# A change to a kernel

A Trainium2 kernel in raw Bass. Each change is traced through the code before it is run; then its result is given, and at the end why.

## The inputs

From the reference program:

~~~python
D_MODEL = 1024
BATCH = 1
SEQ = 256
DEPTH = 2
GRID_W = 64
NA_HEADS = 8
NA_HEAD_DIM = 64
NA_WIDTH = NA_HEADS * NA_HEAD_DIM
NA_WIN_ROWS = 8
NA_WIN_COLS = 16
NA_COL_BLOCK = NA_WIN_COLS
NA_KEY_COL_BLOCK = 2 * NA_WIN_COLS
DIFF_HEADS = 4
DIFF_HEAD_DIM = 64
DIFF_QK_WIDTH = DIFF_HEADS * 2 * DIFF_HEAD_DIM
DIFF_V_WIDTH = DIFF_HEADS * 2 * DIFF_HEAD_DIM
MLA_HEADS = 8
MLA_NOPE_DIM = 64
MLA_ROPE_DIM = 32
MLA_V_DIM = 64
MLA_Q_RANK = 384
MLA_KV_RANK = 256
MLA_WIDTH = MLA_HEADS * MLA_V_DIM
N_BRANCH = 3
BRANCH_WIDTH = 512
D_IN = 3 * NA_WIDTH + 2 * DIFF_QK_WIDTH + DIFF_V_WIDTH + MLA_Q_RANK + MLA_KV_RANK + MLA_ROPE_DIM + N_BRANCH * D_MODEL
D_FF = -(-8 * D_MODEL // (3 * 256)) * 256
ROPE_THETA = 500000.0
DIFF_ROT_DIM = DIFF_HEAD_DIM // 4
Q_BLOCK = 128
DN_ALPHA = (2 * DEPTH) ** 0.25
DN_BETA = (8 * DEPTH) ** -0.25
LN_EPS = 1e-5
RMS_EPS = 1e-6
CHUNK = 128
N_HEADS = 8
N_KV_HEADS = 2
HEAD_DIM = 64
GQA_GROUP = N_HEADS // N_KV_HEADS
SG_HEADS = 8
CONV_W = 3
def setup_inputs(seed=0):
    out = dict(first_inputs(seed))
    for name, value in second_inputs(seed + 1).items():
        if name != "x":
            out[name + "_2"] = value
    return out
def setup_inputs(seed=0):
    import zlib
    import numpy as np
    out = dict(_drawn_inputs(seed))
    spreads = {}
    factors = {'b_gate': 8.0,
     'na_rpb': 8.0,
     'diff_subln_g': 8.0,
     'mla_q_norm_g': 8.0,
     'mla_kv_norm_g': 8.0,
     'w_mla_qb': 3.157,
     'k_norm_g_2': 2.686,
     'sg_norm_g_2': 3.865,
     'conv_b_2': 3.826}
    for name, (base, spread) in spreads.items():
        noise = np.random.default_rng([zlib.crc32(name.encode()), seed]).standard_normal(out[name].shape)
        drawn = base * np.exp(spread * noise) if base else spread * noise
        out[name] = __import__('jax').numpy.asarray(drawn.astype(out[name].dtype))
    for name, factor in factors.items():
        out[name] = (out[name] * factor).astype(out[name].dtype)
    return out
~~~

## The kernel

This version passes the check below. Parts that the changes do not touch are left out, as marked.

~~~python
from contextlib import ExitStack
from collections import defaultdict, namedtuple
from itertools import chain
import math
import concourse.bass as bass
from concourse import mybir
F32 = mybir.dt.float32
F32R = mybir.dt.float32r
BF16 = mybir.dt.bfloat16
ALU = mybir.AluOpType
ACT = mybir.ActivationFunctionType
AX = mybir.AxisListType
P = 128
S = 256
D = 1024
DEPTH = 2
RING = 3
PIECE = 2048
# ... lines 19 to 21 left out
NA_W, DIFF_W = 1536, 1536
MLA_Q, MLA_KV, MLA_R = 384, 256, 32
MLA_COL = NA_W + DIFF_W
PROJ = MLA_COL + MLA_Q + MLA_KV + MLA_R
# ... lines 26 to 29 left out
C = NA_W
# ... lines 31 to 62 left out
Kernel = namedtuple("Kernel", "nc t out m s raws free size first after call bank halves seen")
# ... lines 64 to 66 left out
    def up(self, name, n=1):
        self[name] += n
        return self[name]
def ffn_names(b, L):
    seq = [((b, L, "up", 0), (PIECE, PIECE))]
    for c in range(1, NSTEP):
        seq += [((b, L, "up", c), (PIECE, PIECE)), ((b, L, "dn", c - 1), (PIECE,))]
    return seq + [((b, L, "dn", NSTEP - 1), (PIECE,))]
def gemm_names():
    seq = []
    for L in range(DEPTH):
        seq += [((1, L, "n", j), (PIECE, PIECE)) for j in range(3)]
        seq += [((1, L, "d", j), (PIECE, PIECE)) for j in range(2)]
# ... lines 80 to 88 stand in the diff
        seq += [((1, L, "b", 2, j), (PIECE,)) for j in range(2)]
        seq += [((1, L, "w", j), (PIECE, PIECE)) for j in range(2)]
        seq += ffn_names(1, L)
    for L in range(DEPTH):
        seq += [((2, L, "in", j), (4 * w, 4 * w)) for j, w in enumerate((512, 256, 512, 512))]
        seq += [((2, L, "wo", i), (PIECE, PIECE)) for i in range(2)]
        seq += ffn_names(2, L)
    return seq
def spread(ap, shape, axis=1):
    return ap.unsqueeze(axis).broadcast_to(shape)
def build(nc, t, out):
    first, after, call, size = {}, {}, {}, []
# ... lines 101 to 105 left out
        ps = ctx.enter_context(nc.psum_tensor("ps", [P, 8, 512], F32))
# ... lines 107 to 119 left out
def sync_program(k):
    SP, t, m, s = k.nc.sync, k.t, k.m, k.s
    n = Count()
    def load_piece(src, kts, width, src2=None):
# ... lines 124 to 151 left out
        kt = 0
# ... lines 153 to 159 left out
    def out_of_psum(name):
        for th in range(2):
            bank, nth = k.bank[name, th]
            SP.wait_ge(k.free[bank], nth)
    SP.dma_start(m.x[:], t["x"][0].rearrange("(h p) c -> p h c", p=P)).then_inc(s.x_in, 16)
    for dst, src in ((m.ident[:], t["ident"]), (m.rope[:], t["rope"].rearrange("(h p) c -> p h c", p=P))):
        SP.dma_start(dst, src).then_inc(s.par, 16)
    for L in range(DEPTH):
        w1 = t["w_in"][L].rearrange("(k p) n -> p k n", p=P)
        def load_cols(c0, width):
            for kt in (0, 4):
                load_piece(w1[:, kt:kt + 4, c0:c0 + width], 4, width)
        def load_block(w, kts, c0, width):
            load_piece(w.rearrange("(k p) n -> p k n", p=P)[:, kts[0]:kts[1], c0:c0 + width], kts[1] - kts[0], width)
        def load_gates(i):
            for j in range(2):
                load_cols(PROJ + i * D + j * 512, 512)
        def load_branch(i):
            for j in range(2):
                load_block(t["w_branch"][L, i], (0, 4), j * 512, 512)
        for j in range(5):
            load_cols(j * 512, 512)
        load_cols(MLA_COL, MLA_Q)
# ... lines 183 to 193 stand in the diff
        load_gates(1)
        load_branch(1)
        load_gates(2)
        load_branch(2)
        for j in range(2):
            for kt in (0, 4):
                load_block(t["w_out"][L], (kt, kt + 4), j * 512, 512)
        for j in range(2):
            out_of_psum((1, L, "g", 2, j))
        SP.dma_start(m.vec[:, 0:D], t["ln1_g"][L:L + 1, :].broadcast_to([P, D])).then_inc(s.ln_in, 16)
        SP.dma_start(m.vec[:, D:2 * D], t["ln1_b"][L:L + 1, :].broadcast_to([P, D])).then_inc(s.ln_in, 16)
        load_ffn(t["w_ffn_in"], t["w_ffn_out"], L)
        SP.wait_ge(s.normed, 8 * L + 8)
        SP.dma_start(m.vec[:, 0:D], t["ln_g"][L + 1:L + 2, :].broadcast_to([P, D])).then_inc(s.vec, 16)
        SP.dma_start(m.vec[:, D:2 * D], t["ln_b"][L + 1:L + 2, :].broadcast_to([P, D])).then_inc(s.vec, 16)
    load_parameters(0)
    for L in range(DEPTH):
        w2 = t["w_in_2"][L].rearrange("(k p) n -> p k n", p=P)
        for c0, width in ((0, 512), (512, 256), (768, 512), (1280, 512)):
            for kt in (0, 4):
                load_piece(w2[:, kt:kt + 4, c0:c0 + width], 4, width)
# ... lines 215 to 218 left out
        SP.dma_start(m.vec[:, 0:D], t["ffn_norm_g_2"][L:L + 1, :].broadcast_to([P, D])).then_inc(s.ffn_in, 16)
# ... lines 220 to 228 left out
def pool_program(k):
    PO, t, m, s = k.nc.gpsimd, k.t, k.m, k.s
    n = Count()
    def rsqrt(dst, hv, mul, eps):
        PO.wait_ge(s.moments, n.up("moments"))
        PO.tensor_scalar(dst, dst, mul, eps, ALU.mult, ALU.add).then_inc(s.pool_step, 1)
        PO.wait_ge(s.pool_step, n.up("step"))
        PO.tensor_tensor(dst, dst, hv, ALU.pow).then_inc(s.rstd, 1)
    def rsqrt_moment(th):
        PO.wait_ge(s.moments, n.up("moments"))
        dst = m.small[:, th:th + 1]
        PO.tensor_scalar(dst, m.mv[:, th, 1:2], 1.0, LN_EPS, ALU.mult, ALU.add).then_inc(s.pool_step, 1)
        PO.wait_ge(s.pool_step, n.up("step"))
        PO.tensor_tensor(dst, dst, m.half[:, 0:1], ALU.pow).then_inc(s.rstd, 1)
# ... lines 243 to 245 left out
    for th in range(2):
# ... lines 247 to 250 left out
    for L in range(DEPTH):
        PO.dma_start(m.pcol[:, 0:6], t["pcol1"][L]).then_inc(s.lay, 16)
        PO.dma_start(m.lamc[:], t["lamc"][L:L + 1, :].broadcast_to([P, 2])).then_inc(s.lay, 16)
        PO.dma_start(m.gate[:, 0, 0:256], t["lam"][L:L + 1, :].broadcast_to([P, 256])).then_inc(s.lay, 16)
# ... lines 255 to 257 left out
        PO.dma_start(m.vec[:], t["b_gate"][L:L + 1, 0:2 * D].broadcast_to([P, 2 * D])).then_inc(s.gate_b, 16)
# ... lines 259 to 267 left out
    for L in range(DEPTH):
        for th in range(2):
            rsqrt(*rows(th, 1), 1.0 / D, RMS_EPS)
        PO.wait_ge(s.moments, n.up("moments"))
        ssq = m.small[:, 32:52].rearrange("p (t h) -> p t h", t=2)
        PO.tensor_scalar(ssq, ssq, 1.0 / 64, RMS_EPS, ALU.mult, ALU.add).then_inc(s.pool_step, 1)
        PO.wait_ge(s.pool_step, n.up("step"))
        PO.tensor_tensor(ssq[:, 0, :], ssq[:, 0, :], m.half[:, 0:10], ALU.pow)
        PO.tensor_tensor(ssq[:, 1, :], ssq[:, 1, :], m.half[:, 0:10], ALU.pow).then_inc(s.rstd, 1)
# ... lines 277 to 279 left out
        for th in range(2):
            rsqrt(*rows(28 + th, 1), 1.0 / D, RMS_EPS)
def tensor_program(k):
    PE, m, s = k.nc.tensor, k.m, k.s
    ps = m.ps
    n = Count()
    def gemm(name, kts, outs, width, stat, first=True, last=True, kt0=0, toff=0, turn=None):
# ... lines 287 to 292 left out
        for th in range(2):
            kt = kt0
            if turn:
                PE.wait_ge(s.turn_lo, n["turn_lo"])
# ... lines 297 to 321 left out
    xT, aT, bT = (m.xTh, m.xTl), (m.aTh, m.aTl), (m.bTh, m.bTl)
# ... lines 323 to 328 left out
        for kt in range(4):
# ... lines 330 to 338 left out
    def turn_blocks(src, nkt, bank0):
        for b in range((nkt + 1) // 2):
            bank = ps[:, bank0 + b, :].rearrange("p (k s) -> p k s", k=2)
            for kt in range(2 * b, min(2 * b + 2, nkt)):
                for th in range(2):
                    mm = PE.transpose(bank[:, kt % 2, th * P:(th + 1) * P], src(kt, th), m.ident[:])
            mm.then_inc(s.turned, 1)
    def chunk(name, kts, width, stat, toff=0, before=None):
        i0, c = k.first[name], n.up("chunks")
        for th in range(2):
# ... lines 349 to 376 left out
    def mark(point):
        k.seen[point] = (n["pieces"], len(k.halves))
    def out_of_psum(name):
        for th in range(2):
            bank, nth = k.bank[name, th]
            PE.wait_ge(k.free[bank], nth)
    def filler(stage, steps, share):
        def fill(*point, rest=False):
            taken = 0
            while rest or taken < share:
                width = next(steps, None)
                if width is None:
                    break
                taken += width
            mark(stage + point)
        return fill
    def turn_pair(g0, g, q, kk):
        if g0 + g:
            PE.wait_ge(s.qk_out, g0 + g)
        for j, c in enumerate((q, kk)):
            for th in range(2):
                mm = PE.transpose(ps[:, 6, j * S + th * P:j * S + (th + 1) * P], m.proj[:, th, c:c + P], m.ident[:])
        mm.then_inc(s.qk_turned, 1)
    def score_pair(g0, h0, g):
        PE.wait_ge(s.qk_out, g0 + g + 1)
        if h0 + g:
            PE.wait_ge(s.exped, h0 + 2 * g)
        for th in range(2):
# ... lines 405 to 410 left out
    def turn_probs(p0, i, buf):
        PE.wait_ge(s.probs_in, p0 + i + 1)
        if p0 + i:
            PE.wait_ge(s.probs_out, p0 + i)
        b = ps[:, 5, :].rearrange("p (k s) -> p k s", k=2)
        for kt in range(2):
# ... lines 417 to 419 left out
    def mix_pair(p0, m0, g, v):
        PE.wait_ge(s.probs_out, p0 + 2 * g + 2)
        if m0 + g:
            PE.wait_ge(s.pair_out, m0 + g)
        for kt in range(2):
# ... lines 425 to 430 left out
    def attention(heads, pair, qcol, kcol, dk, vcol, dv, out_bank, begin=None, fill=None, free_out=None):
        per = 2 if pair else 1
        w = P if pair else dk
        g0, h0 = n.up("groups", heads // per) - heads // per, n.up("heads", heads) - heads
        r0 = n.up("rows", heads) - heads
        def turn_qk(g):
            b = ps[0:w, 3, :]
            if g:
                PE.wait_ge(s.qk_out, g0 + g)
# ... lines 440 to 443 left out
        def score(h):
            g = h // per
            lo = 64 * (h % 2) if pair else 0
            PE.wait_ge(s.qk_out, g0 + g + 1)
            if h >= 3:
                PE.wait_ge(s.exped, h0 + h - 2)
# ... lines 450 to 454 left out
        def turn_prob(h):
            b = ps[:, 4, :].rearrange("p (k s) -> p k s", k=2)
            PE.wait_ge(s.exped, h0 + h + 1)
# ... lines 458 to 488 left out
        def up(c, turn=None):
            gemm((b, L, "up", c), (4, 4), wide((0, 1), 2 * FC), 2 * FC, xT, turn=turn)
# ... lines 491 to 508 left out
    for L in range(DEPTH):
        def cols(*name):
            return chunk((1, L, *name), (4, 4), 512, xT)
        def branch(i, j, stat, before=None):
            return chunk((1, L, "b", i, j), (4,), 512, stat, before=before)
        turn = turn_normed(x_cols)
        turn(0)
        def x_ready(th, kt):
            if (th, kt) in ((0, 0), (1, 0)):
                PE.wait_ge(s.turn_lo, n["turn_lo"])
            if (th, kt) == (0, 6):
                turn(1)
        for width in chunk((1, L, "n", 0), (4, 4), 512, xT, before=x_ready):
            pass
        mark((1, L, "n", 0))
        for width in cols("n", 1):
            pass
        mark((1, L, "n", 1))
        g0, h0 = n.up("groups", 4) - 4, n.up("heads", 8) - 8
        p0, m0 = n.up("probs", 8) - 8, n.up("pairs", 4) - 4
        fill = filler((1, L, "na"), chain(cols("n", 2), cols("d", 0), cols("d", 1), chunk((1, L, "lq"), (4, 4), MLA_Q, xT),
                                          chunk((1, L, "lkv"), (4, 4), MLA_KV + MLA_R, xT), cols("d", 2)), 2200)
        out_of_psum((1, L, "n", 0))
        out_of_psum((1, L, "n", 1))
        turn_pair(g0, 0, 0, 512)
        fill(0, 0)
        for g in range(5):
            if g < 4:
                score_pair(g0, h0, g)
            if g < 3:
                turn_pair(g0, g + 1, P * (g + 1), 512 + P * (g + 1))
            fill(g, 1)
            if g:
                turn_probs(p0, 2 * g - 2, (2 * g - 2) % 4)
            fill(g, 2)
            if g:
                turn_probs(p0, 2 * g - 1, (2 * g - 1) % 4)
            fill(g, 3)
            if g == 1:
                out_of_psum((1, L, "n", 2))
# ... lines 549 to 560 stand in the diff
            if (th, kt) == (0, 0):
                PE.wait_ge(s.turn_lo, latents)
        def pairs_ready(m0):
            def ready(th, kt):
# ... lines 565 to 578 stand in the diff
                PE.wait_ge(s.turn_lo, latents)
            if g < 4:
                score_pair(g0, h0, g)
# ... lines 582 to 590 stand in the diff
                PE.wait_ge(s.probs_out, p0 + g)
                PE.wait_ge(s.pair_out, m_na + 4)
                if y0 + g - 1:
                    PE.wait_ge(s.heads_out, y0 + g - 1)
                for th in range(2):
                    for kt in range(2):
                        mm = PE.matmul(ps[:, 7, ((g - 1) % 2 * 2 + th) * P:((g - 1) % 2 * 2 + th + 1) * P],
# ... lines 598 to 619 stand in the diff
                for th in range(2):
                    mm = PE.transpose(ps[0:96, 6, j * S + th * P:j * S + (th + 1) * P], m.proj[:, th, c:c + 96], m.ident[:])
# ... lines 622 to 629 stand in the diff
                for h in (2 * g, 2 * g + 1):
                    PE.wait_ge(s.qk_out, g0 + h + 1)
                    PE.wait_ge(s.exped, h0 + 2 * g)
                    for th in range(2):
                        mm = PE.matmul(ps[:, 3 + h % 2, th * S:(th + 1) * S], m.qk[0:96, h % 2, th * P:(th + 1) * P],
                                       m.qk[0:96, h % 2, S:2 * S], start=True, stop=True)
                    mm.then_inc(s.scored, 1)
            if g < 3:
                turn_latent(2 * g + 2)
            fill(g, 1)
            if g:
                turn_probs(p0, 2 * g - 2, (2 * g - 2) % 4)
            fill(g, 2)
            if g < 3:
                turn_latent(2 * g + 3)
            if g:
                turn_probs(p0, 2 * g - 1, (2 * g - 1) % 4)
            fill(g, 3)
            if g:
                mix_pair(p0, m0, g - 1, 1536)
        fill(5, 0, rest=True)
        for width in branch(2, 0, aT, pairs_ready(m0)):
# ... lines 652 to 661 left out
        for width in branch(2, 1, aT, half_way):
# ... lines 663 to 666 left out
        def merged_ready(th, kt):
            if (th, kt) == (0, 0):
                PE.wait_ge(s.turn_lo, turned[0])
            if (th, kt) == (0, 4):
                turned.append(turn_merged(1, 1))
                PE.wait_ge(s.turn_lo, turned[2])
            if (th, kt) == (1, 0):
                PE.wait_ge(s.turn_lo, turned[3])
        for width in chunk((1, L, "w", 0), (4, 4), 512, xT, before=merged_ready):
            pass
        mark((1, L, "w", 3))
        for i, width in enumerate(cols("w", 1)):
# ... lines 679 to 691 left out
    for L in range(DEPTH):
# ... lines 693 to 701 left out
        PE.wait_ge(s.rotated, 2 * DEPTH + 2 * L + 2)
# ... lines 703 to 716 left out
        PE.wait_ge(s.exped, n["heads"])
# ... lines 718 to 721 left out
        PE.wait_ge(s.turn_lo, n["turn_lo"])
# ... lines 723 to 736 left out
def scalar_program(k):
    AC, t, m, s = k.nc.scalar, k.t, k.m, k.s
    ps = m.ps
# ... lines 740 to 750 left out
    def turn_hi_quarter(th, n4, scale=1.0):
# ... lines 752 to 763 left out
    def evict(name, th):
        L, kind = name[1:3]
        bank, nth = k.bank[name, th]
        o, free = ps[:, bank, :], k.free[bank]
        if kind in ("n", "d"):
            c0 = name[3] * 512 + (C if kind == "d" else 0)
            wait_sum(name, th)
            AC.activation(m.proj[:, th, c0:c0 + 512], o, ACT.Copy).then_inc(free, 1)
        if kind in ("lq", "lkv"):
            c0, width, rank, col = (MLA_COL, MLA_Q, MLA_Q, 24) if kind == "lq" else (MLA_COL + MLA_Q, MLA_KV + MLA_R, MLA_KV, 26)
            wait_sum(name, th)
            q = AC.activation(m.gate[:, th, 512:512 + rank], o[:, 0:rank], ACT.Square, accum_out=m.small[:, col + th:col + th + 1])
            if th:
                q.then_inc(s.moments, 1)
            AC.activation(m.proj[:, th, c0:c0 + width], o[:, 0:width], ACT.Copy).then_inc(free, 1)
        if kind == "g":
            g = m.gate[:, th, (name[3] > 0) * D + name[4] * 512:(name[3] > 0) * D + name[4] * 512 + 512]
            AC.wait_ge(free, nth)
            AC.activation(g, g, ACT.Tanh, scale=0.5).then_inc(s.gate_tanh, 1)
        if kind == "q":
            wait_sum(name, th)
            AC.activation(m.proj[:, th, name[3] * 384:name[3] * 384 + 384], o[:, 0:384], ACT.Copy).then_inc(free, 1)
        if kind == "kv":
            c0 = 768 + name[3] * 384
            wait_sum(name, th)
            AC.activation(m.proj[:, th, c0:c0 + 384].rearrange("p (h e) -> p h e", e=96)[:, :, 0:64],
# ... lines 790 to 799 stand in the diff
            if p_free > 0:
                AC.wait_ge(s.probs_turned, p_free)
            for th in range(2):
                src = m.prob[:, h % 4, th, :] if biased else ps[:, 3 + h % 2, th * S:(th + 1) * S]
                e = AC.activation(m.prob[:, h % 4, th, :], src, ACT.Exp, bias=m.negm[:, h % 4, 1, th:th + 1], scale=scale,
                                  accum_out=m.rs[:, h, th:th + 1])
            e.then_inc(s.exped, 1)
    def probs_out(p0, i, m_free):
        AC.wait_ge(s.probs_turned, p0 + i + 1)
        if m_free > 0:
            AC.wait_ge(s.pairs_mixed, m_free)
        AC.activation(m.probT[:, i % 2, :], ps[:, 5, :], ACT.Copy).then_inc(s.probs_out, 1)
    def pair_hi(m0, g):
        AC.wait_ge(s.pairs_mixed, m0 + g + 1)
        AC.activation(m.aTh[:, g, :], ps[:, 7, (g % 2) * S:(g % 2 + 1) * S], ACT.Copy).then_inc(s.pair_hi, 1)
    def blocks_hi(dst, nkt, bank0, koff=0, gain=None):
        for b in range((nkt + 1) // 2):
# ... lines 817 to 819 left out
            if gain is None:
                AC.activation(dst[:, koff + 2 * b:koff + 2 * b + len(kts), :], bank[:, 0:len(kts), :],
                              ACT.Copy).then_inc(s.turn_hi, 1)
            else:
                for kt in kts:
                    AC.activation(dst[:, koff + kt, :], bank[:, kt % 2, :], ACT.Copy, scale=gain(kt)).then_inc(s.turn_hi, 1)
    def attention(scale, step, heads=8):
        h0, r0 = n.up("heads", heads) - heads, n.up("rows", heads) - heads
        for i in range(heads + 3):
            if i < heads:
# ... lines 830 to 836 left out
                e.then_inc(s.exped, 1)
# ... lines 838 to 842 left out
        return AC.activation(dst, src, ACT.Square, accum_out=m.small[:, col:col + 1])
    AC.dma_start(m.vec[:, 0:D], t["ln_g"][0:1, :].broadcast_to([P, D])).then_inc(s.vec, 16)
    AC.dma_start(m.vec[:, D:2 * D], t["ln_b"][0:1, :].broadcast_to([P, D])).then_inc(s.vec, 16)
    AC.wait_ge(s.init, 1)
    AC.activation(m.small[:, 60:61], m.half[:, 0:1], ACT.Exp)
    for L in range(DEPTH):
# ... lines 849 to 853 left out
        h0, p0, m0 = n.up("heads", 8) - 8, n.up("probs", 8) - 8, n.up("pairs", 4) - 4
        catch(1, L, "na", 0, 0)
        for g in range(5):
            if g < 4:
                exp_pair(h0, p0 + 2 * g - 2, g, 1.0, biased=True)
            catch(1, L, "na", g, 1)
            if g == 0:
                AC.wait_ge(s.lam, L + 1)
                AC.activation(m.small[:, 6:8], m.small[:, 4:6], ACT.Exp).then_inc(s.lam_exp, 1)
            if g:
                probs_out(p0, 2 * g - 2, m0 + g - 1)
            catch(1, L, "na", g, 2)
            if g:
                probs_out(p0, 2 * g - 1, m0 + g - 1)
            catch(1, L, "na", g, 3)
# ... lines 869 to 897 stand in the diff
            if g < 4:
                exp_pair(h0, p0 + 2 * g - 2, g, 96 ** -0.5)
            catch(1, L, "ml", g, 1)
            if g:
                probs_out(p0, 2 * g - 2, m0 + g - 1)
            catch(1, L, "ml", g, 2)
            if g:
                probs_out(p0, 2 * g - 1, m0 + g - 1)
            catch(1, L, "ml", g, 3)
            if g:
                pair_hi(m0, g - 1)
        catch(1, L, "ml", 5, 0)
# ... lines 910 to 913 left out
        for th, n4 in ((1, 0), (0, 1), (1, 1)):
# ... lines 915 to 917 left out
        def up_in(c):
# ... lines 919 to 921 left out
            AC.activation(m.gate[:, :, 0:FC], ps[:, 0:2, 0:FC], ACT.Tanh, scale=0.5).then_inc(s.up_in, 1)
# ... lines 923 to 939 left out
    def squares(o, src):
        sum_squares(m.proj[:, 0, IN2:IN2 + 512], src(0), o)
        sum_squares(m.proj[:, 1, IN2:IN2 + 512], src(1), o + 1).then_inc(s.moments, 1)
    for L in range(DEPTH):
        split(3)
        for th in range(2):
# ... lines 946 to 949 left out
            sum_squares(m.proj[:, th, IN2:IN2 + D], m.x[:, th, :], th).then_inc(s.moments, 1)
        turn_hi(0)
        turn_hi(1)
        def project(j, c0, width, banks, func):
            AC.wait_ge(s.w_used, k.after[2, L, "in", j])
            AC.activation(m.proj[:, :, c0:c0 + width], ps[:, banks:banks + 2, 0:width], func).then_inc(s.proj_out, 1)
# ... lines 956 to 969 left out
        AC.wait_ge(s.heads_out, 4 * DEPTH + L + 1)
        squares(24, lambda th: m.proj[:, th, 0:512])
        blocks_hi(m.xTh, 4, 2, koff=4, gain=lambda kt: m.pcol[:, 4 + kt:5 + kt])
        blocks_hi(m.xTh, 4, 0, gain=lambda kt: m.pcol[:, kt:kt + 1])
        split(2)
        for th in range(2):
            AC.wait_ge(s.x_sum, 2 * DEPTH + 4 * L + 1 + th)
            sum_squares(m.proj[:, th, IN2:IN2 + D], m.x[:, th, :], 28 + th).then_inc(s.moments, 1)
# ... lines 978 to 1015 left out
def vector_program(k):
    DV, m, s = k.nc.vector, k.m, k.s
    ps = m.ps
    n = Count()
    def then(i):
        i.then_inc(s.dve_step, 1)
        DV.wait_ge(s.dve_step, n.up("step"))
# ... lines 1023 to 1031 left out
    def stats(th, n4):
        b = DV.bn_stats(m.bn[:, th, n4, :], m.x[:, th, n4 * 512:n4 * 512 + 512])
        if n4:
            then(b)
            DV.bn_aggr(m.mv[:, th, :], m.bn[:, th, :, :].rearrange("p a b -> p (a b)")).then_inc(s.moments, 1)
    def apply(th):
        DV.wait_ge(s.rstd, n.up("rstd"))
        for n4 in range(2):
# ... lines 1040 to 1042 left out
            DV.scalar_tensor_tensor(out=m.x[:, th, c], in0=m.x[:, th, c], scalar=m.small[:, th:th + 1],
                                    in1=m.vec[:, D + n4 * 512:D + n4 * 512 + 512], op0=ALU.mult,
                                    op1=ALU.add).then_inc(s.normed, 1)
    def turn_lo_quarter(th, n4, scale=1.0):
        h = m.xTh[:, 4 * n4:4 * n4 + 4, th * P:(th + 1) * P]
        DV.wait_ge(s.turn_hi, n.up("turn_hi"))
        DV.scalar_tensor_tensor(out=m.xTl[:, 4 * n4:4 * n4 + 4, th * P:(th + 1) * P],
                                in0=ps[:, 4 + 2 * th + n4, :].rearrange("p (k s) -> p k s", k=4), scalar=scale,
                                in1=h.bitcast(F32), op0=ALU.mult, op1=ALU.subtract).then_inc(s.turn_lo, 1)
    def turn_lo(th):
# ... lines 1053 to 1059 left out
    def out_of_psum(name):
        for th in range(2):
            bank, nth = k.bank[name, th]
            DV.wait_ge(k.free[bank], nth)
    def evict(name, th):
        L, kind = name[1:3]
        bank, nth = k.bank[name, th]
        o, free = ps[:, bank, :], k.free[bank]
        if kind == "lq" and not th:
            rotate_diff(L)
        if name[2:] == ("d", 2) and not th:
            scale_latents(L)
        if kind == "g":
            i, c0 = name[3], (name[3] > 0) * D + name[4] * 512
            v0 = (0, D, 0)[i] + name[4] * 512
            if i < 2:
                DV.wait_ge(s.gate_b, 16 * (L + 1))
            else:
                DV.wait_ge(s.gate_b2, 16 * (L + 1))
            wait_sum(name, th)
            DV.tensor_tensor(m.gate[:, th, c0:c0 + 512], o, m.vec[:, v0:v0 + 512], ALU.add).then_inc(free, 1)
        if kind == "kv":
            c0 = 1536 + name[3] * 256
            DV.wait_ge(s.k_out, n.up("k_out"))
            DV.tensor_copy(m.proj[:, th, c0:c0 + 256].rearrange("p (h e) -> p h e", e=64),
                           o.rearrange("p (h e) -> p h e", e=P)[:, :, 64:128]).then_inc(free, 1)
        if kind == "b":
            i, j = name[3:5]
            g = m.gate[:, th, (i > 0) * D + j * 512:(i > 0) * D + j * 512 + 512]
# ... lines 1089 to 1094 stand in the diff
                add = DV.tensor_tensor(both, both, g, ALU.add)
                if i == 2:
                    add.then_inc(s.merged, 1)
        if kind == "w":
            x = m.x[:, th, name[3] * 512:name[3] * 512 + 512]
            wait_sum(name, th)
            DV.scalar_tensor_tensor(out=x, in0=x, scalar=ALPHA, in1=o, op0=ALU.mult, op1=ALU.add).then_inc(free, 1)
            DV.wait_ge(free, nth)
            stats(th, name[3])
    def catch(*point):
        pieces, halves = k.seen[point]
        for name, th in k.halves[n["halves"]:halves]:
            evict(name, th)
        n["halves"] = halves
        split_to(pieces + RING)
    def rotate_diff(L):
        rows = m.proj[:, :, C:C + 1024].rearrange("p t (h d) -> p t h d", d=64)
        tq = [m.gate[:, :, D + i * P:D + (i + 1) * P].rearrange("p t (h d) -> p t h d", h=16) for i in range(2)]
        for j in range(2):
            out_of_psum((1, L, "d", j))
        rotate(rows[:, :, :, 0:8], rows[:, :, :, 8:16], spread(m.rope[:, :, 0:8], [P, 2, 16, 8], 2),
               spread(m.rope[:, :, 8:16], [P, 2, 16, 8], 2), tq[0], tq[1]).then_inc(s.rotated, 1)
    def scale_latents(L):
        for name, col, wd, o in (("lq", MLA_COL, MLA_Q, 24), ("lkv", MLA_COL + MLA_Q, MLA_KV, 26)):
            out_of_psum((1, L, name))
            DV.wait_ge(s.rstd, n.up("rstd"))
            for th in range(2):
# ... lines 1122 to 1127 stand in the diff
    def maxima(h0, g, scale):
        for h in (2 * g, 2 * g + 1):
            DV.wait_ge(s.scored, h0 + h + 1)
            then(DV.tensor_reduce(m.negm[:, h % 4, 0, :], ps[:, 3 + h % 2, :].rearrange("p (t s) -> p t s", t=2), AX.X, ALU.max))
            DV.tensor_scalar(m.negm[:, h % 4, 1, :], m.negm[:, h % 4, 0, :], -scale, None, ALU.mult).then_inc(s.negm, 1)
    def biased_maxima(h0, p0, g):
        for h in (2 * g, 2 * g + 1):
            DV.wait_ge(s.scored, h0 + h + 1)
            if p0 + 2 * g - 2 > 0:
                DV.wait_ge(s.probs_turned, p0 + 2 * g - 2)
            for th in range(2):
                b = DV.tensor_tensor_reduce(m.prob[:, h % 4, th, :], ps[:, 3 + h % 2, th * S:(th + 1) * S], m.rpb[:, h, th, :], 0.125,
                                            -3e38, ALU.add, ALU.max, m.negm[:, h % 4, 0, th:th + 1])
            then(b)
            DV.tensor_scalar(m.negm[:, h % 4, 1, :], m.negm[:, h % 4, 0, :], -1.0, None, ALU.mult).then_inc(s.negm, 1)
    def normalise_pair(h0, g):
        DV.wait_ge(s.exped, h0 + 2 * g + 2)
        then(DV.reciprocal(m.ri[:, 2 * g:2 * g + 2, :], m.rs[:, 2 * g:2 * g + 2, :]))
# ... lines 1146 to 1150 left out
    def subtract_pair(h0, g):
        DV.wait_ge(s.exped, h0 + 2 * g + 2)
# ... lines 1153 to 1155 left out
        for th in range(2):
            a = DV.tensor_scalar(p2[:, th, :], p2[:, th, :], m.ri[:, 2 * g + 1, th:th + 1], None, ALU.mult)
        then(a)
        for th in range(2):
# ... lines 1160 to 1166 left out
    def blocks_lo(lo, hi, nkt, bank0, koff=0, gain=None):
        for b in range((nkt + 1) // 2):
            kts = range(2 * b, min(2 * b + 2, nkt))
            bank = ps[:, bank0 + b, :].rearrange("p (k s) -> p k s", k=2)
            if gain is None:
                sl = slice(koff + 2 * b, koff + 2 * b + len(kts))
                DV.wait_ge(s.turn_hi, n.up("turn_hi"))
                DV.tensor_tensor(lo[:, sl, :], bank[:, 0:len(kts), :], hi[:, sl, :].bitcast(F32),
                                 ALU.subtract).then_inc(s.turn_lo, 1)
            else:
                DV.wait_ge(s.turn_hi, n.up("turn_hi", len(kts)))
                for kt in kts:
                    DV.scalar_tensor_tensor(out=lo[:, koff + kt, :], in0=bank[:, kt % 2, :], scalar=gain(kt),
                                            in1=hi[:, koff + kt, :].bitcast(F32), op0=ALU.mult,
                                            op1=ALU.subtract).then_inc(s.turn_lo, 1)
    def rotate(x1, x2, c, sn, tmp1, tmp2):
        DV.tensor_tensor(tmp1, x1, sn, ALU.mult)
        then(DV.tensor_tensor(tmp2, x2, sn, ALU.mult))
        DV.tensor_tensor(x1, x1, c, ALU.mult)
        then(DV.tensor_tensor(x2, x2, c, ALU.mult))
        DV.tensor_tensor(x1, x1, tmp2, ALU.subtract)
        return DV.tensor_tensor(x2, x2, tmp1, ALU.add)
    def attention(pair, dk, scale, step, heads=8):
        per = 2 if pair else 1
        w = P if pair else dk
        g0, h0 = n.up("groups", heads // per) - heads // per, n.up("heads", heads) - heads
        n.up("rows", heads)
        def qk_out(g):
            DV.wait_ge(s.qk_turned, g0 + g + 1)
            DV.tensor_copy(m.qk[0:w, g % 2, :], ps[0:w, 3, :]).then_inc(s.qk_out, 1)
        qk_out(0)
        for i in range(heads + 3):
            if i < heads:
# ... lines 1200 to 1203 left out
                if i >= 3:
                    DV.wait_ge(s.exped, h0 + i - 2)
# ... lines 1206 to 1209 left out
    def normalise():
        DV.wait_ge(s.mixed, n["rows"])
        then(DV.reciprocal(m.ri[:], m.rs[:]))
        for th in range(2):
# ... lines 1214 to 1216 left out
        a.then_inc(s.heads_out, 1)
    DV.memset(m.half[:], -0.5).then_inc(s.init, 1)
    DV.wait_ge(s.x_in, 16)
    for th in range(2):
        for n4 in range(2):
            stats(th, n4)
    for L in range(DEPTH):
# ... lines 1224 to 1237 left out
        DV.tensor_reduce(m.small[:, 4:6], lp, AX.X, ALU.add).then_inc(s.lam, 1)
        catch(1, L, "n", 1)
        h0, p0 = n.up("heads", 8) - 8, n.up("probs", 8) - 8
        qk_out(P, 0)
        catch(1, L, "na", 0, 0)
        DV.wait_ge(s.bias8, L + 1)
        for g in range(5):
            if g:
                normalise_pair(h0, g - 1)
            if g < 4:
                biased_maxima(h0, p0, g)
            if g < 3:
                qk_out(P, (g + 1) % 2)
            catch(1, L, "na", g, 1)
            if g == 1:
                DV.wait_ge(s.lam_exp, L + 1)
                then(DV.scalar_tensor_tensor(out=m.small[:, 8:9], in0=m.small[:, 6:7], scalar=-1.0, in1=m.small[:, 7:8],
                                             op0=ALU.mult, op1=ALU.add))
                DV.tensor_tensor(m.small[:, 8:9], m.small[:, 8:9], m.lamc[:, 0:1], ALU.subtract)
                then(DV.tensor_tensor(m.pcol[:, 6:7], m.pcol[:, 5:6], m.lamc[:, 1:2], ALU.mult))
            catch(1, L, "na", g, 2)
            catch(1, L, "na", g, 3)
# ... lines 1260 to 1272 stand in the diff
                subtract_pair(h0, g - 1)
            if g < 4:
                maxima(h0, g, 0.125)
            if g < 3:
                qk_out(P, (g + 1) % 2)
# ... lines 1278 to 1312 stand in the diff
            if g < 4:
                maxima(h0, g, 96 ** -0.5)
            if g < 3:
                qk_out(96, 0)
            catch(1, L, "ml", g, 1)
            catch(1, L, "ml", g, 2)
            if g < 3:
                qk_out(96, 1)
            catch(1, L, "ml", g, 3)
            if g:
                pair_lo(g - 1)
        catch(1, L, "ml", 5, 0)
# ... lines 1325 to 1328 left out
        for th, n4 in ((1, 0), (0, 1), (1, 1)):
# ... lines 1330 to 1335 left out
        def add_down(th, name):
# ... lines 1337 to 1340 left out
            DV.scalar_tensor_tensor(out=m.x[:, th], in0=m.x[:, th], scalar=ALPHA, in1=m.down[:, th], op0=ALU.mult,
                                    op1=ALU.add).then_inc(s.x_sum, 1)
# ... lines 1343 to 1368 left out
        for th in range(2):
# ... lines 1370 to 1373 left out
    for th in range(2):
        apply(th)
    def rms_x(gain, o):
        for th in range(2):
            DV.wait_ge(s.rstd, n.up("rstd"))
            for n4 in range(2):
                c = slice(n4 * 512, n4 * 512 + 512)
                DV.scalar_tensor_tensor(out=m.gate[:, th, c], in0=m.x[:, th, c], scalar=m.small[:, o + th:o + th + 1],
                                        in1=gain[:, c], op0=ALU.mult, op1=ALU.mult).then_inc(s.normed, 1)
    def rms_scale(dst, src, o):
        DV.wait_ge(s.rstd, n.up("rstd"))
        for th in range(2):
            a = DV.tensor_scalar(dst(th), src(th), m.small[:, o + th:o + th + 1], None, ALU.mult)
        a.then_inc(s.sg_out, 1)
    for L in range(DEPTH):
# ... lines 1389 to 1397 left out
        sq = m.gate[:, :, 0:640].rearrange("p t (h d) -> p t h d", d=64)
# ... lines 1399 to 1401 left out
        DV.tensor_reduce(ssq, sq, AX.X, ALU.add).then_inc(s.moments, 1)
        split()
        DV.wait_ge(s.rstd, n.up("rstd"))
        for th in range(2):
            a = DV.tensor_tensor(yh[:, th], yh[:, th], ssq[:, th, :].unsqueeze(2).broadcast_to([P, 10, 64]), ALU.mult)
        then(a)
        for th in range(2):
# ... lines 1409 to 1411 left out
        def rotate_half(th):
# ... lines 1413 to 1415 left out
            tq = [m.gate[:, th, i * 320:(i + 1) * 320].rearrange("p (h a d) -> p h a d", h=10, a=2) for i in (0, 1)]
            rotate(r4[:, :, :, 0, :], r4[:, :, :, 1, :], spread(c4, [P, 10, 2, 16]), spread(s4, [P, 10, 2, 16]),
                   tq[0], tq[1]).then_inc(s.rotated, 1)
# ... lines 1419 to 1434 left out
        def sg_step(i):
            if i == 1:
                DV.wait_ge(s.proj_out, 4 * L + 4)
                then(DV.tensor_tensor(sv, vh, vh, ALU.mult))
                DV.tensor_reduce(ssv, sv, AX.X, ALU.add).then_inc(s.moments, 1)
            if i == 3:
                DV.wait_ge(s.rstd, n.up("rstd"))
# ... lines 1442 to 1444 left out
                DV.tensor_tensor(v, v, spread(m.brow[:, D + 128:D + 640], [P, 2, 512]), ALU.mult).then_inc(s.sg_in, 1)
# ... lines 1446 to 1455 left out
        blocks_lo(m.xTl, m.xTh, 4, 2, koff=4, gain=lambda kt: m.pcol[:, 4 + kt:5 + kt])
        blocks_lo(m.xTl, m.xTh, 4, 0, gain=lambda kt: m.pcol[:, kt:kt + 1])
        split(2)
        def add_down(th, name):
# ... lines 1460 to 1463 left out
            DV.tensor_tensor(m.x[:, th], m.x[:, th], m.down[:, th], ALU.add).then_inc(s.x_sum, 1)
            n.up("x_sum")
        for th in range(2):
# ... lines 1467 to 1499 left out
        for th in range(2):
            add_down(th, (2, L, "dn", NSTEP - 1))
def constants():
# ... lines 1503 to 1505 left out
    def cs(half, theta):
# ... lines 1507 to 1511 left out
    rope = np.concatenate(cs(8, 500000.0) + cs(16, 500000.0)
# ... lines 1513 to 1526 left out
def lay_out(i):
    import numpy as np
    def cols(a):
        return a.reshape(DEPTH, -1, P).transpose(0, 2, 1)
# ... lines 1531 to 1561 left out
~~~

## The check

Each version is built for the chip and then run in the instruction-level simulator with its race detector on. The run must end, and the outputs must be finite and agree with the reference within bounds. A version can fail by a data race, a semaphore race, a deadlock, NaN or inf, wrong values, a read of memory that it has not written, or a refusal by the build. The simulator fills memory that was never written with NaN and refuses most reads of bytes that still belong to an earlier tile.

## Change 1, to the kernel above

~~~diff
--- before.py
+++ after.py
@@ -80,9 +80,9 @@
         seq += [((1, L, "lq"), (4 * MLA_Q,) * 2), ((1, L, "lkv"), (4 * (MLA_KV + MLA_R),) * 2)]
         seq += [((1, L, "d", 2), (PIECE, PIECE))]
         seq += [((1, L, "g", 0, j), (PIECE, PIECE)) for j in range(2)]
-        seq += [((1, L, "b", 0, j), (PIECE,)) for j in range(2)]
         seq += [((1, L, "q", j), (3 * 384,)) for j in range(2)]
         seq += [((1, L, "kv", j), (2 * 512,)) for j in range(2)]
+        seq += [((1, L, "b", 0, j), (PIECE,)) for j in range(2)]
         seq += [((1, L, "g", 1, j), (PIECE, PIECE)) for j in range(2)]
         seq += [((1, L, "b", 1, j), (PIECE,)) for j in range(2)]
         seq += [((1, L, "g", 2, j), (PIECE, PIECE)) for j in range(2)]
@@ -183,11 +183,11 @@
         load_cols(MLA_COL + MLA_Q, MLA_KV + MLA_R)
         load_cols(5 * 512, 512)
         load_gates(0)
-        load_branch(0)
         for j in range(2):
             load_block(t["w_mla_qb"][L], (0, 3), j * 384, 384)
         for j in range(2):
             load_block(t["w_mla_kvb"][L], (0, 2), j * 512, 512)
+        load_branch(0)
         for j in range(2):
             out_of_psum((1, L, "g", 0, j))
         SP.dma_start(m.vec[:, 0:D], t["b_gate"][L:L + 1, 2 * D:3 * D].broadcast_to([P, D])).then_inc(s.gate_b2, 16)
@@ -549,12 +549,19 @@
             if g:
                 mix_pair(p0, m0, g - 1, 1024)
         fill(5, 0, rest=True)
+        g0, h0 = n.up("groups", 4) - 4, n.up("heads", 8) - 8
+        m_na, p0, y0 = m0, n.up("probs", 4) - 4, 4 * L
+        PE.wait_ge(s.rotated, 2 * L + 1)
+        turn_pair(g0, 0, C, C + 512)
         for i, width in enumerate(cols("g", 0, 0)):
             if i in (4, 9, 15):
                 mark((1, L, "df", "pre", i))
-        PE.wait_ge(s.latent_out, 2 * L + 2)
-        turn_blocks(lambda kt, th: m.proj[:, th, MLA_COL + kt * P:MLA_COL + (kt + 1) * P], 3, 3)
-        turn_blocks(lambda kt, th: m.proj[:, th, MLA_COL + MLA_Q + kt * P:MLA_COL + MLA_Q + (kt + 1) * P], 2, 5)
+            if i == 4:
+                PE.wait_ge(s.latent_out, 2 * L + 2)
+                PE.wait_ge(s.exped, h0)
+                PE.wait_ge(s.probs_out, p0)
+                turn_blocks(lambda kt, th: m.proj[:, th, MLA_COL + kt * P:MLA_COL + (kt + 1) * P], 3, 3)
+                turn_blocks(lambda kt, th: m.proj[:, th, MLA_COL + MLA_Q + kt * P:MLA_COL + MLA_Q + (kt + 1) * P], 2, 5)
         n.up("turn_lo", 5)
         latents = n["turn_lo"]
         def latent_ready(th, kt):
@@ -565,14 +572,11 @@
                 if th == 0:
                     PE.wait_ge(s.pair_out, m0 + kt + 1)
             return ready
-        g0, h0 = n.up("groups", 4) - 4, n.up("heads", 8) - 8
-        m_na, p0, y0 = m0, n.up("probs", 4) - 4, 4 * L
-        steps = [cols("g", 0, 1)] + [branch(0, j, aT, pairs_ready(m_na)) for j in range(2)]
+        steps = [cols("g", 0, 1)]
         steps += [chunk((1, L, "q", j), (3,), 384, bT, before=latent_ready) for j in range(2)]
         steps += [chunk((1, L, "kv", j), (2,), 512, bT, toff=3, before=latent_ready) for j in range(2)]
+        steps += [branch(0, j, aT, pairs_ready(m_na)) for j in range(2)]
         fill = filler((1, L, "df"), chain(*steps), 1500)
-        PE.wait_ge(s.rotated, 2 * L + 1)
-        turn_pair(g0, 0, C, C + 512)
         fill(0, 0)
         for g in range(5):
             if g == 0:
@@ -582,9 +586,10 @@
             if g < 3:
                 turn_pair(g0, g + 1, C + P * (g + 1), C + 512 + P * (g + 1))
             fill(g, 1)
+            fill(g, 2)
             if g:
                 turn_probs(p0, g - 1, (2 * g - 2) % 4)
-            fill(g, 2)
+            fill(g, 3)
             if g == 1:
                 out_of_psum((1, L, "d", 2))
             if g:
@@ -598,22 +603,9 @@
                                        m.probT[:, (g - 1) % 2, kt * S + th * P:kt * S + (th + 1) * P],
                                        m.proj[:, kt, C + 1024 + P * (g - 1):C + 1024 + P * g], start=kt == 0, stop=kt == 1)
                 mm.then_inc(s.heads_mixed, 1)
-            fill(g, 3)
         fill(5, 0, rest=True)
-        for i, width in enumerate(cols("g", 1, 0)):
-            if i in (4, 9, 15):
-                mark((1, L, "ml", "pre", i))
-        PE.wait_ge(s.subln, L + 1)
-        turn_blocks(lambda kt, th: m.proj[:, th, C + 1024 + kt * P:C + 1024 + (kt + 1) * P], 4, 3)
-        n.up("turn_lo", 4)
-        diff = n["turn_lo"]
-        def diff_ready(th, kt):
-            if (th, kt) == (0, 0):
-                PE.wait_ge(s.turn_lo, diff)
         g0, h0 = n.up("groups", 8) - 8, n.up("heads", 8) - 8
         p0, m0 = n.up("probs", 8) - 8, n.up("pairs", 4) - 4
-        steps = [cols("g", 1, 1)] + [branch(1, j, bT, diff_ready) for j in range(2)] + [cols("g", 2, j) for j in range(2)]
-        fill = filler((1, L, "ml"), chain(*steps), 1700)
         def turn_latent(h):
             PE.wait_ge(s.qk_out, g0 + h)
             for j, c in enumerate((96 * h, 768 + 96 * h)):
@@ -622,8 +614,23 @@
             mm.then_inc(s.qk_turned, 1)
         PE.wait_ge(s.rotated, 2 * L + 2)
         turn_latent(0)
+        for i, width in enumerate(cols("g", 1, 0)):
+            if i in (4, 9, 15):
+                mark((1, L, "ml", "pre", i))
+            if i == 4:
+                turn_latent(1)
+            if i == 11:
+                PE.wait_ge(s.subln, L + 1)
+                PE.wait_ge(s.exped, h0)
+                turn_blocks(lambda kt, th: m.proj[:, th, C + 1024 + kt * P:C + 1024 + (kt + 1) * P], 4, 3)
+        n.up("turn_lo", 4)
+        diff = n["turn_lo"]
+        def diff_ready(th, kt):
+            if (th, kt) == (0, 0):
+                PE.wait_ge(s.turn_lo, diff)
+        steps = [cols("g", 1, 1)] + [branch(1, j, bT, diff_ready) for j in range(2)] + [cols("g", 2, j) for j in range(2)]
+        fill = filler((1, L, "ml"), chain(*steps), 1500)
         fill(0, 0)
-        turn_latent(1)
         PE.wait_ge(s.turn_lo, diff)
         for g in range(5):
             if g < 4:
@@ -790,10 +797,15 @@
                           o.rearrange("p (h e) -> p h e", e=P)[:, :, 0:64], ACT.Copy).then_inc(s.k_out, 1)
     def catch(*point):
         pieces, halves = k.seen[point]
-        for name, th in k.halves[n["halves"]:halves]:
-            evict(name, th)
+        ended = k.halves[n["halves"]:halves]
         n["halves"] = halves
+        for name, th in ended:
+            if name[2] != "g":
+                evict(name, th)
         split_to(pieces + RING)
+        for name, th in ended:
+            if name[2] == "g":
+                evict(name, th)
     def exp_pair(h0, p_free, g, scale, biased=False):
         for h in (2 * g, 2 * g + 1):
             AC.wait_ge(s.negm, h0 + h + 1)
@@ -869,29 +881,36 @@
             if g:
                 pair_hi(m0, g - 1)
         catch(1, L, "na", 5, 0)
-        for i in (4, 9, 15):
-            catch(1, L, "df", "pre", i)
+        catch(1, L, "df", "pre", 4)
         blocks_hi(m.bTh, 3, 3, gain=lambda kt: m.pcol[:, kt:kt + 1])
         blocks_hi(m.bTh, 2, 5, koff=3, gain=lambda kt: m.pcol[:, 3 + kt:4 + kt])
+        for i in (9, 15):
+            catch(1, L, "df", "pre", i)
         h0, p0 = n.up("heads", 8) - 8, n.up("probs", 4) - 4
         catch(1, L, "df", 0, 0)
         for g in range(5):
             if g < 4:
                 exp_pair(h0, p0 + g - 1, g, 0.125)
             catch(1, L, "df", g, 1)
+            catch(1, L, "df", g, 2)
             if g:
                 probs_out(p0, g - 1, 0)
-            catch(1, L, "df", g, 2)
+            catch(1, L, "df", g, 3)
             if g:
                 AC.wait_ge(s.heads_mixed, n.up("diff"))
+                for th in range(2):
+                    q = AC.activation(m.gate[:, th, D + 256:D + 384], ps[:, 7, ((g - 1) % 2 * 2 + th) * P:((g - 1) % 2 * 2 + th + 1) * P],
+                                      ACT.Square, accum_out=m.small[:, 15 + 4 * th + g:16 + 4 * th + g])
+                if g == 4:
+                    q.then_inc(s.moments, 1)
                 AC.activation(m.proj[:, :, C + 1024 + P * (g - 1):C + 1024 + P * g],
                               ps[:, 7, (g - 1) % 2 * S:((g - 1) % 2 + 1) * S].rearrange("p (t d) -> p t d", t=2),
                               ACT.Copy).then_inc(s.heads_out, 1)
-            catch(1, L, "df", g, 3)
         catch(1, L, "df", 5, 0)
-        for i in (4, 9, 15):
+        for i in (4, 9):
             catch(1, L, "ml", "pre", i)
         blocks_hi(m.bTh, 4, 3, gain=lambda kt: m.pcol[:, 6:7])
+        catch(1, L, "ml", "pre", 15)
         h0, p0, m0 = n.up("heads", 8) - 8, n.up("probs", 8) - 8, n.up("pairs", 4) - 4
         catch(1, L, "ml", 0, 0)
         for g in range(5):
@@ -1089,6 +1108,8 @@
             wait_sum(name, th)
             DV.wait_ge(s.gate_tanh, 12 * L + 4 * i + 2 * j + th + 1)
             DV.scalar_tensor_tensor(out=g, in0=g, scalar=1.0, in1=o, op0=ALU.add, op1=ALU.mult).then_inc(free, 1)
+            if (i, j) == (0, 0):
+                rotate_latent(L, th)
             if i:
                 both = m.gate[:, th, j * 512:j * 512 + 512]
                 DV.wait_ge(free, nth)
@@ -1122,6 +1143,22 @@
                 y = m.proj[:, th, col:col + wd]
                 a = DV.tensor_scalar(y, y, m.small[:, o + th:o + th + 1], None, ALU.mult)
             a.then_inc(s.latent_out, 1)
+    def rotate_latent(L, part):
+        qf = m.proj[:, :, 0:768].rearrange("p t (h e) -> p t h e", e=96)
+        kf = m.proj[:, :, 768:1536].rearrange("p t (h e) -> p t h e", e=96)
+        kr = m.proj[:, :, PROJ - MLA_R:PROJ]
+        cs, sn = m.rope[:, :, 16:32], m.rope[:, :, 32:48]
+        tq = [m.gate[:, :, D + 512 + i * P:D + 512 + (i + 1) * P].rearrange("p t (h d) -> p t h d", h=8) for i in range(2)]
+        if not part:
+            for j in range(2):
+                out_of_psum((1, L, "q", j))
+            rotate(qf[:, :, :, 64:80], qf[:, :, :, 80:96], spread(cs, [P, 2, 8, 16], 2), spread(sn, [P, 2, 8, 16], 2),
+                   tq[0], tq[1])
+        else:
+            tk = [m.gate[:, :, D + 768 + i * 16:D + 784 + i * 16] for i in range(2)]
+            then(rotate(kr[:, :, 0:16], kr[:, :, 16:32], cs, sn, tk[0], tk[1]))
+            DV.tensor_copy(kf[:, 0, :, 64:96], spread(kr[:, 0, :], [P, 8, 32]))
+            DV.tensor_copy(kf[:, 1, :, 64:96], spread(kr[:, 1, :], [P, 8, 32])).then_inc(s.rotated, 1)
     def qk_out(rows, buf):
         DV.wait_ge(s.qk_turned, n.up("groups"))
         DV.tensor_copy(m.qk[0:rows, buf, :], ps[0:rows, 6, :]).then_inc(s.qk_out, 1)
@@ -1260,13 +1297,14 @@
             if g:
                 pair_lo(g - 1)
         catch(1, L, "na", 5, 0)
-        for i in (4, 9, 15):
-            catch(1, L, "df", "pre", i)
-        blocks_lo(m.bTl, m.bTh, 3, 3, gain=lambda kt: m.pcol[:, kt:kt + 1])
-        blocks_lo(m.bTl, m.bTh, 2, 5, koff=3, gain=lambda kt: m.pcol[:, 3 + kt:4 + kt])
         h0 = n.up("heads", 8) - 8
         n.up("probs", 4)
         qk_out(P, 0)
+        catch(1, L, "df", "pre", 4)
+        blocks_lo(m.bTl, m.bTh, 3, 3, gain=lambda kt: m.pcol[:, kt:kt + 1])
+        blocks_lo(m.bTl, m.bTh, 2, 5, koff=3, gain=lambda kt: m.pcol[:, 3 + kt:4 + kt])
+        for i in (9, 15):
+            catch(1, L, "df", "pre", i)
         catch(1, L, "df", 0, 0)
         for g in range(5):
             if g:
@@ -1278,35 +1316,20 @@
             for i in (1, 2, 3):
                 catch(1, L, "df", g, i)
         catch(1, L, "df", 5, 0)
-        y = m.proj[:, :, C + 1024:C + 1536].rearrange("p t (h d) -> p t h d", d=P)
-        sq = m.gate[:, :, D:D + 512].rearrange("p t (h d) -> p t h d", d=P)
-        ss = m.small[:, 16:24].rearrange("p (t h) -> p t h", t=2)
-        DV.wait_ge(s.heads_out, 4 * L + 4)
-        then(DV.tensor_tensor(sq, y, y, ALU.mult))
-        DV.tensor_reduce(ss, sq, AX.X, ALU.add).then_inc(s.moments, 1)
-        catch(1, L, "ml", "pre", 4)
-        qf = m.proj[:, :, 0:768].rearrange("p t (h e) -> p t h e", e=96)
-        kf = m.proj[:, :, 768:1536].rearrange("p t (h e) -> p t h e", e=96)
-        kr = m.proj[:, :, PROJ - MLA_R:PROJ]
-        cs, sn = m.rope[:, :, 16:32], m.rope[:, :, 32:48]
-        tq = [m.gate[:, :, D + 512 + i * P:D + 512 + (i + 1) * P].rearrange("p t (h d) -> p t h d", h=8) for i in range(2)]
-        for j in range(2):
-            out_of_psum((1, L, "q", j))
-        then(rotate(qf[:, :, :, 64:80], qf[:, :, :, 80:96], spread(cs, [P, 2, 8, 16], 2), spread(sn, [P, 2, 8, 16], 2),
-                    tq[0], tq[1]))
-        then(rotate(kr[:, :, 0:16], kr[:, :, 16:32], cs, sn, tq[0][:, :, 0, :], tq[1][:, :, 0, :]))
-        DV.tensor_copy(kf[:, 0, :, 64:96], spread(kr[:, 0, :], [P, 8, 32]))
-        DV.tensor_copy(kf[:, 1, :, 64:96], spread(kr[:, 1, :], [P, 8, 32])).then_inc(s.rotated, 1)
-        catch(1, L, "ml", "pre", 9)
-        DV.wait_ge(s.rstd, n.up("rstd"))
-        DV.tensor_tensor(y, y, ss.unsqueeze(3).broadcast_to([P, 2, 4, P]), ALU.mult).then_inc(s.subln, 1)
-        catch(1, L, "ml", "pre", 15)
-        blocks_lo(m.bTl, m.bTh, 4, 3, gain=lambda kt: m.pcol[:, 6:7])
         h0 = n.up("heads", 8) - 8
         n.up("probs", 8)
         qk_out(96, 0)
+        catch(1, L, "ml", "pre", 4)
+        qk_out(96, 1)
+        catch(1, L, "ml", "pre", 9)
+        y = m.proj[:, :, C + 1024:C + 1536].rearrange("p t (h d) -> p t h d", d=P)
+        ss = m.small[:, 16:24].rearrange("p (t h) -> p t h", t=2)
+        DV.wait_ge(s.heads_out, 4 * L + 4)
+        DV.wait_ge(s.rstd, n.up("rstd"))
+        DV.tensor_tensor(y, y, ss.unsqueeze(3).broadcast_to([P, 2, 4, P]), ALU.mult).then_inc(s.subln, 1)
+        blocks_lo(m.bTl, m.bTh, 4, 3, gain=lambda kt: m.pcol[:, 6:7])
+        catch(1, L, "ml", "pre", 15)
         catch(1, L, "ml", 0, 0)
-        qk_out(96, 1)
         for g in range(5):
             if g:
                 normalise_pair(h0, g - 1)
~~~

### Trace

1. Hunks, in order.
- gemm_names and the SP loads: branch 0 moves behind `q` and `kv`.
- PE, diff stage: `turn_pair` (bank 6) moves ahead of gate (0,0). The latent `turn_blocks` (banks 3, 4, 5) move inside that chunk at i==4 with two new waits. Fills are regrouped.
- PE, latent stage: `turn_latent(0)` and `turn_latent(1)` move earlier, `turn_blocks` (banks 3, 4) goes to i==11, and the share becomes 1500.
- ACT: `catch` runs the "g" tanh after the split. `Square` of bank 7 goes to `gate[D+256:D+384]`, with sums in `small[16:24]` and `moments`.
- DV: the new `rotate_latent` is called from the b(0,0) evictions. `qk_out` moves earlier, and the square and reduce are gone.

2. Piece order. The names now run g0, q, kv, b0. SP runs `load_gates(0)`, the q loads, the kv loads, `load_branch(0)`. PE's chain is `cols("g",0,1)`, q, kv, branch. All three agree.

3. Does a kv eviction overwrite diff q too early? DV writes `c0 = 1536 + name[3] * 256`, columns 1536 to 2048, and C = 1536, so these are the diff q columns. `turn_pair` for pair 3 is emitted at g=2, after seven fills: (0,0), three at g=0, three at g=1.
With one yield per k-tile and half, as the marks at 4, 9 and 15 suggest, gate (0,1) gives 16 steps of 512, q gives 12 of 384, kv 8 of 512 and b 16 of 512. At share 1500, fills 1 to 5 take 15 gate steps. Fill 6 takes one gate and three q, fill 7 four q (seven so far), fill 8 four more, and fill 9 one q and three kv. The first kv half therefore ends in fill 9, point (2,2), after pair 3 was transposed. DV waits for that later PE sum. The overwrite is ordered.

4. Columns 0 to 1536 held NA q, k and v. All NA `mix_pair` matmuls precede the q chunk on PE, and the Trainium skill says matmuls start and complete in program order. The ACT writes wait for the later sum.

5. Latent transposes at i==4. Banks 3 and 4 were read by NA maxima and exp; `PE.wait_ge(s.exped, h0)` covers all eight NA heads, and exp itself follows the DV maxima. Bank 5 is covered by `PE.wait_ge(s.probs_out, p0)`. The scores that reuse banks 3 and 4 wait on `turn_lo, latents`; `blocks_lo` with a gain posts 3+2, matching `n.up("turn_lo", 5)`.

6. Early `turn_pair`. `rotated, 2 * L + 1` comes from `rotate_diff`, which first waits for both d halves to leave PSUM. The qk_out wait on the four NA groups frees bank 6. DV then does `qk_out(P, 0)` before pre 4. qk slot 0 was last read by the NA score of g=2, earlier on PE. No cycle: PE reaches i==4 on pieces already split, and `latent_out` comes from the DV evictions caught before `qk_out`.

7. Diff loop, g=1: PE runs fill 1, fill 2, `turn_probs`, fill 3, mix. ACT runs catch 1, catch 2, `probs_out`, catch 3, Square. DV runs `subtract_pair`, maxima, `qk_out`, the catches. The middle and last trips keep that order. At g=4 no score is issued, only the last mix. Bank 7 is rewritten only after `heads_out`, which follows both Squares on ACT.

8. Can delaying tanh deadlock? In ml, g(1,1) ends at step 16, in fill 6, and b(1,0) half 0 at step 20, in fill 7. The branch eviction thus needs a tanh from an earlier catch. The later wait on `free` is a threshold and remains met. The split bodies are left out.

9. `rotate_latent`. Continuing the fills: 10 takes three kv, 11 two kv and one b, 12 to 16 bring b to 4, 7, 10, 13 and 16. Part 0 runs about (3,2), part 1 about (4,1), both after q and kv were evicted. `out_of_psum` covers q, and the kv evictions wait `k_out`. Part 0 lost its `then`, but part 1 uses separate temporaries `tk` at D+768, so none of its reads meets part 0's writes. `rotated` is posted by the last copy, and PE waits 2L+2 before `turn_latent(0)`.

10. Sums. For g = 1 to 4, column 15+4*th+g gives 16 to 19 and 20 to 23, the range of `ss`. `moments` fires on th=1 of g=4, after all eight Squares in ACT's FIFO. The earlier lq and lkv increments also come from ACT, so a Pool wait meets them in order. ACT reads of PSUM and an SBUF accumulator are used the same way for lq.

11. Scratch: do gate columns D+256 to D+384 meet another writer? `rotate_diff` uses D to D+256 and `rotate_latent` D+512 to D+800, both disjoint. Gate (1,0) eviction on DV writes D to D+512. Its half 0 is caught at pre 9, while `DV.wait_ge(s.heads_out, 4 * L + 4)` now stands after that catch. PE itself waited only for y0+3 heads. So the g=4 Square needs another path to DV.

12. Such a path can be the weight split. ACT performs `catch(1, L, "df", 5, 0)` after the Square and DV performs the same split range before pre 9. If a piece is newly split there, and the low half waits on ACT's high half, the Square is ordered first. Whether a piece is new there depends on whether `chunk` counts the finished b(0,1) piece before or after its last yield: fill 16, point (4,3), stops exactly on that yield. Counted after, (5,0) gains one piece; counted before, none is gained until i==11. The bodies of `chunk` and `split_to` are left out, so this stays open. Half 1 is caught at pre 15, after the heads_out wait, and is safe.

13. ml start. `turn_latent(1)` waits `qk_out`, g0+1, which is DV `qk_out(96, 0)`. The i==11 transposes wait `subln` and `exped, h0`, so banks 3 and 4 are free of diff scores. DV reaches `subln` after pre 9, which PE passes earlier. Scores wait `turn_lo, diff`, four posts against `n.up("turn_lo", 4)`. No cycle.

14. Weighing. Values, banks, counts and waiting order close on the printed lines. The riskiest new access is the last ACT Square into `gate[D+256:D+384]` against DV's gate (1,0) half 0. A data race there is possible, not certain; the split exchange in the catch at (df,5,0) is the line expected to close it. The forecast leans to a pass, with a data race as the chief alternative.

Verdict before the run: it passes the check (chance of passing: 56 in 100).

### Result

The version failed with a data race.

~~~text
RaceCondition: Single-core race (core 0)
WRITE(gate) without proper synchronization with prior op WRITE(gate) which is Activation instruction #132, but this WRITE is only synchronized with Activation instructions through #131.
Prior Instruction I-9097 : ACT Activation wait:S[heads_mixed]>=4 out=[dt.float32@gate_set+1280:[[4096, 128], [1, 128]], dt.float32@small_set+19:[[64, 128], [1, 1]]] in=[dt.float32@ps_set+3840:[[4096, 128], [1, 128]], 0, 1, 0] func=ActivationFunctionType.Square 
Current Instruction I-11104 : DVE TensorTensor wait:S[th0_sum]>=17 out=[dt.float32@gate_set+1024:[[4096, 128], [1, 512]]] in=[dt.float32@ps_set+512:[[4096, 128], [1, 512]], dt.float32@vec_set+1024:[[2048, 128], [1, 512]]] op=AluOpType.add  update:S[free1]++1
~~~

## Trying a fix

Step 11 found it: I-9097 is the g=4, th=0 Square (`small` column 19, `gate` 1280 = D+256), I-11104 the DV eviction of gate (1,0), half 0 (1024 to 1536). The change left `heads_out` behind pre 9; the wait must precede that catch.

~~~diff
--- before.py
+++ after.py
@@ -1322,8 +1322,8 @@
         catch(1, L, "ml", "pre", 4)
         qk_out(96, 1)
+        DV.wait_ge(s.heads_out, 4 * L + 4)
         catch(1, L, "ml", "pre", 9)
         y = m.proj[:, :, C + 1024:C + 1536].rearrange("p t (h d) -> p t h d", d=P)
         ss = m.small[:, 16:24].rearrange("p (t h) -> p t h", t=2)
-        DV.wait_ge(s.heads_out, 4 * L + 4)
         DV.wait_ge(s.rstd, n.up("rstd"))
         DV.tensor_tensor(y, y, ss.unsqueeze(3).broadcast_to([P, 2, 4, P]), ALU.mult).then_inc(s.subln, 1)
~~~

The fourth `heads_out` increment sits on the ACT Copy behind both g=4 Squares, so the eviction follows them. No count changes. ACT reaches that Copy without `qk_out(96, 1)` or any later DV step, so no cycle is added, and the `y` multiply still follows the wait. The remaining risk is a fault hidden later, in the ml stage or layer 1, from left-out bodies; a pass is likely. Chance of passing: 84 in 100.

The patched version passed the check.

The pass confirms that DV's wait, set ahead of pre 9, closes the race; the patched version was not run on a chip. It cures the fault with a real order and undoes no part of the change. It gives up letting DV's pre 9 catch, its weight split included, run before the last ACT Copy. The wait could also stand before pre 4, where it would hold back `qk_out(96, 1)` too.

## Why change 1 failed

Two engines that touch the same bytes, at least one of them writing, need an ordering that the program states: that is the rule behind the message. Before the change DV itself squared into this range, with the `heads_out` wait ahead of every "ml" catch, and its `then` wait on that square ordered the two writes; the `heads_out` wait stood there for the read of `y`. A chip is exposed too: the Trainium skill's architecture page calls unsynchronised concurrent access a real hazard, and a late Square would replace gate sums.

The trace in hindsight. Step 11 had the exact pair, the half and the misplaced wait. Step 12 then looked for a rescue through the weight split, "Whether a piece is new there depends", and left it open. Step 14 nevertheless counted that exchange as "the line expected to close it". That was assumed, not shown.

The printed code spoke against it. The gate branch of DV's `evict` waits on `gate_b` and on the PE sum, and neither names ACT's Square. With no printed wait covering the fourth head before pre 9, the forecast belonged on a data race. A split happening to be caught between the two writes would have been an accident of piece counts, not a guard written for this scratch.

The sum columns of step 10 and the safety of half 1 in step 12 hold. Step 5 misnamed a reader: the NA exp is `biased` and reads `m.prob`, so of maxima and exp only `biased_maxima` reads banks 3 and 4 there. The `exped` wait still covers it, because exp follows those maxima.

To carry over. When a computation with scratch moves to another engine, find the wait, or the chain of waits, that orders that scratch against each access of the same columns by another engine, and check that it still stands ahead of whichever access comes later.
